# A change to a kernel

A Trainium2 kernel in Tile. Each change is traced through the code before it is run; then its result is given, and at the end why.

## The inputs

From the reference program:

~~~python
D_MODEL = 1024
BATCH = 1
SEQ = 512
DEPTH = 1
DEC_BATCH = 1
DEC_SEQ = 64
PAST_LEN = 256
CHUNK = 64
Q_BLOCK = 128
EPS = 1e-6
SSD_HEADS = 8
SSD_HEAD_DIM = 64
SSD_WIDTH = SSD_HEADS * SSD_HEAD_DIM
SSD_GROUPS = 2
D_STATE = 128
CONV_W = 4
CONV_DIM = SSD_WIDTH + 2 * SSD_GROUPS * D_STATE
MLA_HEADS = 8
QK_NOPE = 64
QK_ROPE = 32
V_HEAD = 64
Q_LORA = 256
KV_LORA = 128
MLA_WIDTH = MLA_HEADS * V_HEAD
ROPE_BASE = 10000.0
MIX_WIDTH = SSD_WIDTH + MLA_WIDTH
S_Z = SSD_WIDTH
S_XBC = S_Z + CONV_DIM
S_DT = S_XBC + SSD_HEADS
S_Q = S_DT + Q_LORA
IN_PROJ = S_Q + KV_LORA + QK_ROPE
D_FF = -(-(8 * D_MODEL) // (3 * 256)) * 256
kernel_name = "hybrid_ssd_mla_streaming_step"
~~~

The reference program's inputs, by name, type and shape:

~~~text
x_prompt: float32 [1, 512, 1024]
x_sample: float32 [1, 64, 1024]
cache_mla_ckv: float32 [1, 1, 256, 128]
cache_mla_krope: float32 [1, 1, 256, 32]
state_ssm: float32 [1, 1, 8, 64, 128]
state_conv: float32 [1, 1, 3, 1024]
w_in: float32 [1, 1024, 1960]
w_uq: float32 [1, 256, 768]
w_uk: float32 [1, 128, 8, 64]
w_uv: float32 [1, 128, 8, 64]
w_out: float32 [1, 1024, 1024]
norm_mix: float32 [1, 1024]
q_norm: float32 [1, 256]
kv_norm: float32 [1, 128]
ssd_norm: float32 [1, 512]
conv_w: float32 [1, 4, 1024]
conv_b: float32 [1, 1024]
dt_bias: float32 [1, 8]
a_log: float32 [1, 8]
d_skip: float32 [1, 8]
norm_ffn: float32 [1, 1024]
w_gate: float32 [1, 1024, 2816]
w_up: float32 [1, 1024, 2816]
w_down: float32 [1, 2816, 1024]
norm_final: float32 [1024]
~~~

## The kernel

This version passes the check below. Parts that the changes do not touch are left out, as marked.

~~~python
from contextlib import ExitStack
import numpy as np
import concourse.bacc as bacc
import concourse.bass as bass
import concourse.tile as tile
from concourse import mybir
from concourse.bass_utils import run_bass_kernel_spmd
from concourse._compat import with_exitstack
F32 = mybir.dt.float32
F32R = mybir.dt.float32r
AF = mybir.ActivationFunctionType
ALU = mybir.AluOpType
AX = mybir.AxisListType.X
PSUM = bass.MemoryType.PSUM
DRAM = bass.MemoryType.DRAM
P = 128
D = 1024
KT = D // P
TP, TS = 512, 64
T = TP + TS
TH = T // 2
PAST = 256
NKEY = T + PAST
H = 8
LQ, LKV = 256, 128
NOPE, ROPE, HD = 64, 32, 64
DFF = 2816
FT = DFF // P
FH = FT // 2
EPS = 1e-6
SCALE = (NOPE + ROPE) ** -0.5
UPW = 3 + TP + 3 + TS
LAST = 18
BLOCKS = tuple(range(0, LAST - 1, 4))
C_NM, C_NF, C_NL, C_QN, C_KN, C_SN = 0, 8, 16, 24, 26, 27
C_CW, C_CB, C_DS, C_DB, C_AL, C_N = 31, 63, 71, 75, 83, 91
WT_XBC, WT_Z = 0, 8
SM_M = 48
ORDER_CONV = "c3 c6 D c0 c2 U K R c4 c1 c5 c7 Q"
ORDER_SSD = "z0 a4 e4 b4 a0 z2 z1 s4 e0 a1 e1 z3 b0 P g4 s0 a2 g0 b1 s1 v0 v1 e2 a3 e3 g1 p0 b2 q00 k00 k01 q01 p1 k11 s2 b3 s3 g3 g2 k10 q10"
ORDER_ATT = "q11 N S03 y0 y1 y2 S01 S02 S00 S04 S13 y3 T00 X t0 S12 S11 T02 T01 F0 S14 p2 q20 V0 k20 k21 q21 S23 S10 W0 p3 T11 S24 S22 q30 F2 T12 T10 S21 k30 q31 k31 F3 S20 t1 V1 W1 S33 S32 T20 S30 t2 T21 T22 S34 V2 W2 T32 S31 F4 F5 F7 T31 T30 t3 F6 W3 V3"
ORDER_FFN = "O0 O1 Q0 G0 O2 x0 O3 Q1 Q3 O5 x1 Q2 O4 Q4 O6 x2 O7 Q5 x3 Q7 Q6"
@with_exitstack
def hybrid_layer_kernel(ctx: ExitStack, tc: tile.TileContext, a, o):
    nc = tc.nc
    pe, act, dve, pool, sp = nc.tensor, nc.scalar, nc.vector, nc.gpsimd, nc.sync
    def open_pool(name, **kw):
        p = tc.tile_pool(name=name, reuse_waits="tile", **kw)
        return p, p.__enter__()
    def close(p):
        p.__exit__(None, None, None)
    cst = ctx.enter_context(tc.tile_pool(name="cst", bufs=1))
    tpool = ctx.enter_context(tc.tile_pool(name="tpool", bufs=7))
    wpool = ctx.enter_context(tc.tile_pool(name="wpool", bufs=8))
    midp = ctx.enter_context(tc.tile_pool(name="midp", bufs=1))
    cpool = ctx.enter_context(tc.tile_pool(name="cpool", bufs=5))
    a_, apool = open_pool("apool", bufs=4)
    y_, ypool = open_pool("ypool", bufs=4, side="right")
    dpool = ctx.enter_context(tc.tile_pool(name="dpool", bufs=1, space=DRAM))
    psA_, psA = open_pool("psA", bufs=2, space=PSUM)
    def slot(pl, tag, name, **kw):
        return pl.tile([P, 2, T], F32, tag=tag, name=name, **kw)
    def tmp(name, w=T):
        return tpool.tile([P, UPW], F32, tag="t", name=name)[:, :w]
    def halves(ap):
        return ap.rearrange("p (a b) -> p a b", a=2)
    par = cst.tile([P, C_N], F32, name="par")
    act.dma_start(par, a["par"])
    act.preload_act_table_set("natural_log_exp_and_others")
    ident = cst.tile([P, P], F32, name="ident")
    upper = cst.tile([P, P], F32, name="upper")
    ones = cst.tile([P, P], F32, name="ones")
    pool.memset(ones, 1.0)
    epsb = cst.tile([P, 1], F32, name="epsb")
    pool.memset(epsb, EPS)
    nepsb = cst.tile([P, 1], F32, name="nepsb")
    pool.memset(nepsb, -0.5 * EPS)
    def col(c):
        return par[:, c : c + 1]
    wout, win = [wpool], [wpool]
    def wslot(wp, name, dt=F32):
        return wp.tile([P, 1024], dt, tag="w", name=name)
    def split_weights(raw, name, wp=None):
        n = raw.shape[1]
        hi, lo = (wslot(wp or wout[0], f"{z}_{name}", F32R)[:, :n] for z in ("wh", "wl"))
        act.copy(hi, raw)
        dve.tensor_tensor(lo, raw, hi.bitcast(F32), ALU.subtract)
        return hi, lo
    def weights(src, n, name):
        raw = wslot(win[0], f"wr_{name}")
        sp.dma_start(raw[:, :n], src)
        return split_weights(raw[:, :n], name)
    def product(ps, terms, n, start=True, stop=True, m=P):
        last = len(terms) - 1
        for k, ((whi, wlo), (xhi, xlo)) in enumerate(terms):
            for i, (w, x) in enumerate(((whi, xhi), (whi, xlo), (wlo, xhi))):
                for hf in range(2):
                    pe.matmul(
                        ps[:m, hf, :n], w, x[:, hf * n : (hf + 1) * n],
                        start=start and k == 0 and i == 0, stop=stop and k == last and i == 2,
                    )
    def wk(w, k, m=P):
        return tuple(z[:, k * m : (k + 1) * m] for z in w)
    def hilo(s):
        r = s.bitcast(F32R)
        return r[:, 0], r[:, 1]
    def split_scaled(s, src, g):
        act.activation(s.bitcast(F32R)[:, 0], src, AF.Copy if g is None else AF.Identity, scale=1.0 if g is None else g)
        if g is None:
            dve.tensor_tensor(s.bitcast(F32R)[:, 1], src, s[:, 0], ALU.subtract)
        else:
            dve.scalar_tensor_tensor(s.bitcast(F32R)[:, 1], src, g, s[:, 0], ALU.mult, ALU.subtract)
    def sum_squares(ssq, src, first):
        if first:
            act.activation(ssq, src, AF.Square)
        else:
            q = tmp("sq", src.shape[1])
            act.activation(q, src, AF.Square)
            dve.tensor_tensor(ssq, ssq, q, ALU.add)
    def mm_tile(name):
        return psA.tile([P, 2, 512], F32, tag="mm", name=name)
    def channel_sums(ssq, ps):
        for hf in range(2):
            pe.matmul(ps[:, hf, :TH], ones, ssq[:, hf * TH : (hf + 1) * TH], start=True, stop=True)
        return ps
    def norm_steps(R, src, n, view=lambda z: z, eps=True):
        w = R.shape[1] if len(R.shape) == 2 else T
        y0, nv, u = (view(tmp(f"nr_{z}", w)) for z in "yvu")
        def first():
            act.activation(y0, src, AF.Ln, scale=1.0 / n, bias=epsb if eps else 0.0)
            dve.tensor_scalar(nv, src, -0.5 / n, -0.5 * EPS if eps else 0.0, ALU.mult, ALU.add)
            act.activation(y0, y0, AF.Exp, scale=-0.5)
            act.activation(u, y0, AF.Square)
        def second():
            dve.tensor_tensor(u, u, nv, ALU.mult)
            dve.scalar_tensor_tensor(R, u, 1.5, y0, ALU.add, ALU.mult)
        return first, second, nv
    def norm_half(R, src, n, view=lambda z: z):
        first, second, nv = norm_steps(R, src, n, view)
        first()
        second()
        return nv
    def norm_factor(R, ps, n):
        norm_half(halves(R), ps[:, :, :TH], n, halves)
    NF = 3
# ... lines 146 to 149 left out
    R1 = cst.tile([P, T], F32, name="R1")
    R1h = halves(R1)
    pss = [psS.tile([P, 2, 512], F32, name=f"ps_first{i}") for i in range(2)] + [mm_tile("ps_first2")]
# ... lines 153 to 155 left out
    xsd, bc, sz = (midp.tile([P, 4, T], F32, tag=z, name=z) for z in ("xsd", "bc", "sz"))
    xrs = []
    for k in range(KT):
# ... lines 159 to 161 left out
        wr = st.tile([P, NF * P], F32, tag="raw", name=f"wr_first{k}", bufs=KT)
        wh = st.tile([P, NF * P], F32R, tag="hi", name=f"wh_first{k}")
        wl = st.tile([P, NF * P], F32R, tag="lo", name=f"wl_first{k}")
# ... lines 165 to 178 left out
    ckv = ckp.tile([P, 2, NKEY], F32R, name="ckv")
    krall = ckp.tile([ROPE, NKEY], F32, name="krall")
    qk_, qkp = open_pool("qkp", bufs=1, side="right")
    qk_bufs = [
        (qkp.tile([100, 2, T], F32, name=f"qs{i}"), qkp.tile([100, 2, NKEY], F32, name=f"ks{i}")) for i in range(2)
# ... lines 184 to 210 left out
    def small_ps(tag, name):
        return psb.tile([P, 512], F32, tag=tag, name=name)
    def norm_ps():
        return psb.tile([P, 2, 512], F32, tag="nm", name="ps_norm", bufs=1)
    def steps(order, **do):
        for z in order.split():
            do[z[0]](*(int(i) for i in z[1:]))
    def in_tile(t, m=P):
        w = weights(a["w_in"][t][:, : KT * m], KT * m, f"in{t}")
        ps = mm_tile(f"ps_in{t}")
        product(ps, [(wk(w, k, m), xs[k]) for k in range(KT)], TH, m=m)
        return ps[:m, :, :TH]
    k1, k2, kr1, kr2, kt, qt0, qt1 = (
        rotp.tile([P, T], F32, name=z) for z in ("k1", "k2", "kr1", "kr2", "kt", "qt0", "qt1")
    )
    wsm = rotp.tile([P, KT, SM_M], F32, name="w_small")
# ... lines 227 to 236 left out
        cols = slice(hf * TH, (hf + 1) * TH)
# ... lines 238 to 258 left out
    NCH = 5
    NC8 = NCH * H
    g1 = lambda name, w=NC8: ckp.tile([P, w], F32, name=name)
    ch = lambda z: z.rearrange("p (c h) -> p c h", h=H)
    dt, e, s1, qq, acc = g1("dt"), g1("sp_e"), g1("sp_s"), g1("sp_q"), g1("sp_a")
    ea, dA, cum, ncum = g1("ea", H), g1("dA"), g1("cum"), g1("ncum")
    cumT = ckp.tile([NC8, P], F32, name="cumT")
    cumD = dpool.tile([NC8, P], F32, name="cumD")
    def step_sizes():
        pdt = small_ps("sc", "ps_dt")
        for c in range(NCH):
            n = P if c < 4 else TS
            pe.transpose(pdt[:n, c * 24 : c * 24 + 24], k1[0:24, c * P : c * P + n], ident[:24, :24])
        pool.memset(dt, 0.0)
        dv = pdt[:, : 24 * NCH].rearrange("p (c h) -> p c h", h=24)[:, :, 16:24]
        dve.tensor_copy(ch(dt)[:, :4], dv[:, :4])
# ... lines 275 to 278 left out
        act.preload_act_table_set("exp_and_others")
        dve.tensor_scalar(s1, e, 2.0, None, ALU.add)
        dve.reciprocal(s1, s1)
        dve.tensor_tensor(s1, s1, e, ALU.mult)
        dve.tensor_tensor(qq, s1, s1, ALU.mult)
        dve.tensor_scalar(acc, qq, 1.0 / 15, None, ALU.mult)
        for d in (13, 11, 9, 7, 5, 3):
            dve.scalar_tensor_tensor(acc, acc, 1.0 / d, qq, ALU.add, ALU.mult)
        dve.scalar_tensor_tensor(acc, acc, 1.0, s1, ALU.add, ALU.mult)
        dve.tensor_scalar(dt, dt, 0.0, None, ALU.max)
        dve.scalar_tensor_tensor(dt, acc, 2.0, dt, ALU.mult, ALU.add)
        pool.memset(dt[TS:, 4 * H :], 0.0)
        act.activation(ea, par[:, C_AL : C_AL + H], AF.Exp)
        dve.scalar_tensor_tensor(ch(dA), ch(dt), -1.0, ea.unsqueeze(1).to_broadcast([P, NCH, H]), ALU.mult, ALU.mult)
    def step_sums():
        pcum = small_ps("sc", "ps_cum")
        pe.matmul(pcum[:, :NC8], upper, dA, start=True, stop=True)
        dve.tensor_copy(cum, pcum[:, :NC8])
        dve.tensor_scalar(ncum, pcum[:, :NC8], -1.0, None, ALU.mult)
    def step_rows():
        pct = small_ps("sc", "ps_cumT")
        pe.transpose(pct[:NC8, :P], cum, ident)
        dve.tensor_copy(cumT, pct[:NC8, :P])
        pool.dma_start(cumD, cumT)
    hcw = cst.tile([P, 40], F32, name="hcw")
    dve.tensor_scalar(hcw, par[:, C_CW : C_CW + 40], 0.5, None, ALU.mult)
    hist = cst.tile([P, 8, 3], F32, name="hist")
    sp.dma_start(hist, a["state_convT"])
    nconv = cst.tile([P, 8, 6], F32, name="nconv")
    def conv_tile(t):
        ps = in_tile(WT_XBC + t)
        up = tmp(f"up{t}", UPW)
        pool.memset(up[:, 0:3], 0.0)
        act.copy(up[:, 3 + TP : 6 + TP], hist[:, t])
        dve.tensor_tensor(up[:, 3 : 3 + TH], ps[:, 0], R1[:, :TH], ALU.mult)
        dve.tensor_tensor(up[:, 3 + TH : 3 + TP], ps[:, 1, : TP - TH], R1[:, TH:TP], ALU.mult)
        dve.tensor_tensor(up[:, 6 + TP :], ps[:, 1, TP - TH :], R1[:, TP:], ALU.mult)
        pool.tensor_copy(nconv[:, t, 0:3], up[:, TP : TP + 3])
        pool.tensor_copy(nconv[:, t, 3:6], up[:, UPW - 3 :])
        n = UPW - 3
        acc = tmp(f"cacc{t}", n)
# ... lines 320 to 327 left out
    def k_rope():
        kr = (kr1, kr2)
        c16, s16 = cs[0:16, 0], cs[0:16, 1]
        for i, (f, g, op) in enumerate(((c16, s16, ALU.subtract), (s16, c16, ALU.add))):
            dve.tensor_tensor(kr[i][0:16], k1[0:16], f, ALU.mult)
            dve.tensor_tensor(kt[0:16], k2[0:16], g, ALU.mult)
            dve.tensor_tensor(kr[i][0:16], kr[i][0:16], kt[0:16], op)
            pool.dma_start(krall[i * 16 : i * 16 + 16, :T], kr[i][0:16])
        pool.dma_start(krall[:, T:], a["cache_kropeT"])
        pool.dma_start(o["kropeT"], krall[:, :T])
    rrp = []
    def q_rope():
        w = weights(a["w_uqr"], 512, "uqr")
        rr = []
        for i in range(2):
            ps = mm_tile(f"ps_qr{i}")
            product(ps, [(wk(w, 2 * i + k), cqn[k]) for k in range(2)], TH)
            rr.append(ps[:, :, :TH])
        c0, c1 = halves(cs[:, 0]), halves(cs[:, 1])
        s = slot(cpool, "c", "rrp")
        for i, (f, g, u, op) in enumerate(((c0, c1, qt0, ALU.subtract), (c1, c0, qt1, ALU.add))):
            dve.tensor_tensor(halves(s[:, i]), rr[0], f, ALU.mult)
            dve.tensor_tensor(halves(u), rr[1], g, ALU.mult)
            dve.tensor_tensor(s[:, i], s[:, i], u, op)
        rrp.append(s)
    steps(ORDER_CONV, c=conv_tile, D=step_sizes, U=step_sums, K=k_rope, R=step_rows, Q=q_rope)
    close(rw_)
    close(rot_)
    win[0] = wpool
    close(psB_)
    close(psA_)
    psQ_, psq = open_pool("psQ", bufs=3, space=PSUM)
    psH_, psh = open_pool("psH", bufs=2, space=PSUM)
    def bank(tag, name):
        return (psq if tag == "sc" else psh).tile([P, 512], F32, tag=tag, name=name, bufs={"sc": 3, "pp": 3, "hm": 2}[tag])
    def product_halves(terms, n, name, evac, hfs=(0, 1)):
        for hf in hfs:
            ps = bank("hm", f"{name}_{hf}")
            cols = slice(hf * n, (hf + 1) * n)
            for k, ((whi, wlo), (xhi, xlo)) in enumerate(terms):
                for i, (w, x) in enumerate(((whi, xhi), (whi, xlo), (wlo, xhi))):
                    pe.matmul(
                        ps[:, :n], w, x[:, cols], start=k == 0 and i == 0, stop=k == len(terms) - 1 and i == 2,
                    )
            evac(ps[:, :n], cols)
    def z_tile(t):
        w = weights(a["w_in"][WT_Z + t], 1024, f"z{t}")
        zh, th = tmp(f"zh{t}"), tmp(f"zt{t}")
        def evac(ps, cols):
            dve.scalar_tensor_tensor(zh[:, cols], ps, 0.5, R1[:, cols], ALU.mult, ALU.mult)
        product_halves([(wk(w, k), xs[k]) for k in range(KT)], TH, f"ps_z{t}", evac)
        act.activation(th, zh, AF.Tanh)
        dve.scalar_tensor_tensor(sz[:, t], th, 1.0, zh, ALU.add, ALU.mult)
    ssd_, sd = open_pool("ssd", bufs=2, side="right")
    hs = sd.tile([P, 512], F32, tag="hT", name="h_s0", bufs=3)
    sp.dma_start(hs, a["state_ssmT"])
    half, pre = {}, {}
    hT = {4: hs, 0: None}
    def chunk_a(c):
        L = P if c < 4 else TS
        t0 = c * P
        tk = slice(t0, t0 + L)
        cb = sd.tile([P, H, P], F32, tag="cumb", name=f"cumb{c}")
        sp.dma_start(cb, cumD[c * H : c * H + H].unsqueeze(0).to_broadcast([P, H, P]))
        el = sd.tile([P, H], F32, tag="el", name=f"el{c}")
        act.activation(el, cb[:, :, L - 1], AF.Exp)
        ecp = sd.tile([P, 4, P], F32, tag="ecp", name=f"ecp{c}")
        for j in range(2):
            src = cumD[c * H : c * H + H].rearrange("(a b) l -> a b l", b=2)[:, j]
            sp.dma_start(ecp[64 * j : 64 * j + 64], src.unsqueeze(0).to_broadcast([64, 4, P]))
        px = bank("sc", f"ps_x{c}")
        for t in range(4):
            pe.transpose(px[:L, t * P : t * P + P], xsd[:, t, tk], ident)
        xdt = sd.tile([P, 512], F32, tag="xdt", name=f"xdt{c}")
# ... lines 402 to 409 left out
        bt = sd.tile([P, 256], F32, tag="bt", name=f"bt{c}")
        act.copy(bt[:L], pb[:L, :256])
        half[c] = L, tk, cb, ecp, el, xdt, pb, bt
    def chunk_e(c):
        L, tk, cb, ecp, el, xdt, pb, bt = half.pop(c)
        pool.affine_select(
            out=cb[:L, :, :L], in_=cb[:L, :, :L], pattern=[[0, H], [1, L]], compare_op=ALU.is_ge, fill=-1e30,
            base=0, channel_multiplier=-1,
        )
        E = sd.tile([P, H, P], F32, tag="E", name=f"E{c}")
# ... lines 420 to 422 left out
        xw = sd.tile([P, 512], F32, tag="xw", name=f"xw{c}")
# ... lines 424 to 433 left out
    def chunk_b(c):
        L, tk, ecp, el, xdt, bt, xw, wts = pre[c]
        yv = xsd[:, :, tk]
        py = bank("pp", f"ps_y{c}")
# ... lines 438 to 444 left out
        for t in range(4):
            dve.scalar_tensor_tensor(
                xsd[:, t, tk], xsd[:, t, tk], col(C_DS + t), py[:, t * P : t * P + L], ALU.mult, ALU.add,
            )
        if hT[c] is not None:
            pi = bank("pp", f"ps_i{c}")
            for p in range(4):
# ... lines 452 to 454 left out
    def chunk_s(c):
# ... lines 456 to 460 left out
        hn = sd.tile([P, 512], F32, tag="hT", name=f"h_{c}", bufs=3)
        if h is None:
            act.copy(hn, pst)
        else:
            hv = lambda z: z.rearrange("p (h q) -> p h q", h=H)
            dve.tensor_tensor(hv(hn), hv(h), el.unsqueeze(2).to_broadcast([P, H, HD]), ALU.mult)
            dve.tensor_tensor(hn, hn, pst, ALU.add)
# ... lines 468 to 473 left out
    def gate(c):
        L = P if c < 4 else TS
        tk = slice(c * P, c * P + L)
        yv = xsd[:, :, tk]
        dve.tensor_tensor(yv, yv, sz[:, :, tk], ALU.mult)
        q = tmp(f"ysq{c}", 4 * L).rearrange("p (t l) -> p t l", t=4)
        act.activation(q, yv, AF.Square)
        ps = bank("pp", f"ps_g{c}")[:, :L]
        for t in range(4):
            pe.matmul(ps, ones, q[:, t], start=t == 0, stop=t == 3)
        act.copy(ssy[:, tk], ps)
    KTILES = [(i * P, P) for i in range(4)] + [(TP, TS), (T, P), (T + P, P)]
# ... lines 486 to 500 left out
    def pair_proj(p):
# ... lines 502 to 507 left out
        if p < 2:
            sp.dma_start(ks[64:96], krall.unsqueeze(1).to_broadcast([ROPE, 2, NKEY]))
        def evac_q(ps, cols):
            for j in range(2):
                (dve.tensor_copy if j else act.copy)(qs[0:64, j, cols], ps[64 * j : 64 * j + 64])
        def evac_k(ps, cols):
            for j in range(2):
                act.copy(ks[0:64, j, cols], ps[64 * j : 64 * j + 64])
# ... lines 516 to 520 left out
    def table():
        act.preload_act_table_set("natural_log_exp_and_others")
    pairs = dict(p=pair_proj, q=lambda p, hf: qk_steps[p][0](hf), k=lambda p, hf: qk_steps[p][1](hf))
    steps(ORDER_SSD, z=z_tile, a=chunk_a, e=chunk_e, b=chunk_b, s=chunk_s, g=gate, v=v_tiles, P=table, **pairs)
    sp.dma_start(o["convT"], nconv)
    close(ssd_)
    att_, ap_ = open_pool("att", bufs=1, side="right")
    prs, pts = {}, {}
    def soft(p, i, scs, nk):
        n = len(scs)
        mx = ap_.tile([P, 2], F32, tag="mx", name="mx", bufs=4)
        sm = ap_.tile([P, 2], F32, tag="sm", name="sm", bufs=4)
        pr = ap_.tile([P, n, nk], F32, tag=f"pr{i}", name=f"pr_{p}_{i}", bufs=2)
# ... lines 534 to 537 left out
        for j in range(n):
            if j:
                act.activation(pr[:, j], pr[:, j], AF.Identity, scale=sm[:, j : j + 1])
            else:
                dve.tensor_scalar(pr[:, j], pr[:, j], sm[:, j : j + 1], None, ALU.mult)
        prs[p, i] = pr
    def scores(p, i):
# ... lines 545 to 559 left out
    SBLOCKS = ((0, 0, TS), (1, TS, P), (2, TS + P, P))
    def turn(p, b0):
        bs = ((0,), (1,), (2, 3))[b0]
        w = sum(4 - b for b in bs) * P
        pt = ap_.tile([P, 2, w], F32, tag=f"pt{bs[0]}", name=f"pt{p}_{bs[0]}")
        for j in range(2):
            pp, k = bank("pp", f"ptp{p}_{bs[0]}_{j}"), 0
            for b in bs:
                pts[p, b, j] = pt[:, j, k : k + (4 - b) * P]
                for i in range(b, 4):
                    pe.transpose(pp[:, k : k + P], prs[p, i][:, j, b * P : b * P + P], ident)
                    k += P
            (dve.tensor_copy if j else act.copy)(pt[:, j], pp[:, :w])
    def turn_s(p):
        pt = ap_.tile([P, 3 * P], F32, tag="pts", name=f"pts{p}")
        pp = bank("pp", f"ptp{p}_s")
        for b, k0, kn in SBLOCKS:
            pe.transpose(pp[:kn, b * P : b * P + P], prs[p, 4][:, 0, k0 : k0 + kn], ident)
        act.copy(pt[:TS, :P], pp[:TS, :P])
        dve.tensor_copy(pt[:, P : 3 * P], pp[:, P : 3 * P])
        pts[p, 4] = pt
    def cat(p, pv, q):
        if p not in ocs:
            ocs[p] = slot(cpool, "c", f"cat_o{p}")
        o = ocs[p]
        act.copy(o.bitcast(F32R)[:, 0, q], pv)
        dve.tensor_tensor(o.bitcast(F32R)[:, 1, q], pv, o[:, 0, q], ALU.subtract)
    def values(p):
        pv = bank("pp", f"pv{p}")
        for b in range(4):
            for j in range(2):
                h = 2 * p + j
                pe.matmul(
                    pv[64 * j : 64 * j + 64, b * P :], V[b][:, h * HD : (h + 1) * HD], pts[p, b, j],
                    start=b == 0, stop=True, skip_group_check=b > 0,
                )
        cat(p, pv, slice(0, TP))
    def values_s(p):
        pv = bank("pp", f"pvs{p}")[:, :TS]
        for b, k0, kn in SBLOCKS:
            for j in range(2):
                h = 2 * p + j
                pe.matmul(
                    pv[64 * j : 64 * j + 64], V[4 + b][:kn, h * HD : (h + 1) * HD],
                    pts[p, 4][:kn, b * P + j * TS : b * P + j * TS + TS], start=b == 0, stop=b == 2,
                )
        cat(p, pv, slice(TP, T))
    w_o, begun = {}, set()
    def out_tile(hfs, t):
        terms = []
        for hf in hfs:
            if (hf, t // 2) not in w_o:
                w_o[hf, t // 2] = weights(a["w_out"][hf, t // 2], 1024, f"out{hf}_{t}")
            w = tuple(z[:, t % 2 * 512 : t % 2 * 512 + 512] for z in w_o[hf, t // 2])
            x = cat_y if hf == 0 else [hilo(ocs[k]) for k in range(4)]
            terms += [(wk(w, k), x[k]) for k in range(4)]
        begun.add(t)
        def evac(ps, cols):
            dve.tensor_tensor(x2[t][:, cols], ps, x2[t][:, cols], ALU.add)
        product_halves(terms, TH, f"ps_o{hfs[-1]}_{t}", evac)
    cat_y, x2, x2t = [], [], []
    Ry = tmp("Ry")
    def norm_y():
        for hf in range(2):
            cols = slice(hf * TH, (hf + 1) * TH)
            norm_half(Ry[:, cols], ssy[:, cols], 512)
    def cat_tile(t):
        dve.scalar_tensor_tensor(xsd[:, t], xsd[:, t], col(C_SN + t), Ry, ALU.mult, ALU.mult)
        s = slot(ypool, "a1", f"cat_y{t}")
        split_scaled(s, xsd[:, t], None)
        cat_y.append(hilo(s))
    def load_x2():
        for i2, tag in enumerate(("bc", "sz")):
            z = midp.tile([P, 4, T], F32, tag=tag, name=f"x2_{i2}")
            sp.dma_start(z, a["xT"][:, 4 * i2 : 4 * i2 + 4])
            x2t.append(z)
            x2.extend(z[:, j] for j in range(4))
    ocs = {}
    steps(
        ORDER_ATT, g=gate, N=norm_y, y=cat_tile, X=load_x2, S=scores, T=turn, t=turn_s, V=values, W=values_s,
        F=lambda t: out_tile((0,), t), **pairs,
# ... lines 641 to 645 left out
    w2pool = ctx.enter_context(tc.tile_pool(name="w2pool", bufs=10, reuse_waits="tile"))
    xop = ctx.enter_context(tc.tile_pool(name="xop", bufs=1, reuse_waits="tile"))
    fz = midp.tile([P, 4, T], F32, tag="xsd", name="fz")
# ... lines 649 to 652 left out
    def x_operands(kp):
        last = len(xops) == 3
        if last:
            close(y_)
            pl = ctx.enter_context(tc.tile_pool(name="xop_last", bufs=1, reuse_waits="tile"))
        z = (pl if last else xop).tile([P, 2, 7, TH], F32, name=f"xop{kp}")
        zr = z.bitcast(F32R)
        e, d, t13, t24 = (tmp(f"xv{kp}_{i}").rearrange("p (a b) -> p a b", a=2) for i in range(4))
        for i, v in enumerate((e, d)):
            act.activation(v, halves(x2[2 * kp + i]), AF.Identity, scale=col(C_NF + 2 * kp + i))
        dve.tensor_tensor(t13[:, 0], e[:, 1], e[:, 0], ALU.subtract)
        dve.tensor_tensor(t13[:, 1], e[:, 1], d[:, 1], ALU.subtract)
        dve.tensor_tensor(t24[:, 0], d[:, 1], t13[:, 0], ALU.subtract)
        dve.tensor_tensor(t24[:, 1], d[:, 0], t24[:, 0], ALU.subtract)
        for v, r in ((e[:, :1], XB11), (d, XB21), (t13, XT1), (t24, XT2)):
            r = slice(r, r + v.shape[1])
            act.copy(zr[:, 0, r], v)
            dve.tensor_tensor(zr[:, 1, r], v, z[:, 0, r], ALU.subtract)
        xops[kp] = zr
    def gu_weights(f):
        return block_weights(*(a["w_gu"][f, :, i] for i in range(2)), f"gu{f}", lambda z: z.rearrange("p (e b m) -> e p b m", e=2, m=P))
    def down_weights(f, h):
        ts, n = (slice(4 * h, 4 * h + 4), 4) if h is not None else (slice(0, KT), 2)
        src = a["w_down"][ts, :, f * P : (f + n) * P].rearrange("(t i) k c -> i k t c", i=2)
        return block_weights(src[0], src[1], f"db{f}_{h}", lambda z: z.rearrange("p (b e m) -> e p b m", e=2, m=P))
    def halves_of(z):
        return z.rearrange("p (e b m) -> e p b m", e=2, m=P)
    def block_weights(src1, src2, name, blocks):
        n = len(gu_dma)
        sums = dve
        r2, r1, s1, s2 = (wslot((w2pool, wpool)[n > 0], f"{name}_{z}") for z in range(4))
        shaped = lambda z: z if len(src1.shape) == 2 else z.rearrange("p (t c) -> p t c", t=src1.shape[1])
        sp.dma_start(shaped(r2), src2)
        gu_dma.append(sp.dma_start(shaped(r1), src1).ins)
        l, r = ((lambda z, i=i: (blocks if z is r1 or z is r2 else halves_of)(z)[i]) for i in range(2))
        sums.tensor_tensor(l(s1), l(r2), r(r2), ALU.add)
        sums.tensor_tensor(l(s2), l(r2), l(r1), ALU.subtract)
        sums.tensor_tensor(r(s1), l(s1), l(r1), ALU.subtract)
        sums.tensor_tensor(r(s2), r(r1), r(s1), ALU.subtract)
        a22 = wslot(w2pool, f"{name}_a22", F32R)
        act.copy(l(a22), r(r2))
        out = {"A22": (l(a22), r(a22))}
        for names, w in (("A11", "A12"), r1), (("S1", "S2"), s1), (("S3", "S4"), s2):
            hi, lo = split_weights(w, f"{name}_{names[0]}", wp=w2pool)
            for i, z in enumerate(names):
                out[z] = tuple((blocks if w is r1 else halves_of)(y)[i] for y in (hi, lo))
        dve.tensor_tensor(r(a22), r(r2), l(a22).bitcast(F32), ALU.subtract)
        return out
    w_gu, squared, gu_dma = {}, [], []
    held, blocks, fz2, wpair = {}, [], [], [None]
    def square(t):
        sum_squares(ss2, x2[t], not squared)
        squared.append(t)
    def prefetch(f):
        w_gu[f] = gu_weights(f)
    def last_out(t):
        hfs = (1,) if t in begun else (0, 1)
        if t == 6:
            with tc.issue_after(gu_dma[0]):
                out_tile(hfs, t)
        else:
            out_tile(hfs, t)
    steps(ORDER_FFN, G=prefetch, O=last_out, Q=square, x=x_operands)
    KPS = tuple(int(z[1]) for z in ORDER_FFN.split() if z[0] == "x")
    PRODUCTS = (("A11", XB11), ("A12", XB21), ("S4", XB22), ("A22", XT4), ("S1", XT1), ("S2", XT2), ("S3", XT3))
    def block_product(ps, w, i, kps=KPS, first=True, last=True, onto=False):
        n, xi = PRODUCTS[i - 1]
        for kp in kps:
            (whi, wlo), x = (z[:, kp] for z in w[n]), xops[kp][:, :, xi]
            for j, (p, q) in enumerate(((whi, x[:, 0]), (whi, x[:, 1]), (wlo, x[:, 0]))):
                pe.matmul(
                    ps, p, q, start=not onto and first and kp == kps[0] and j == 0,
                    stop=onto or (last and kp == kps[-1] and j == 2), skip_group_check=onto,
                )
    def fbank(tag, name):
        return bank(tag, name)[:, :TH]
    prod = {}
    ss3 = ctx.enter_context(tc.tile_pool(name="ss3pool", bufs=1, reuse_waits="tile")).tile([P, T], F32, name="ss3")
    HC = [slice(hf * TH, (hf + 1) * TH) for hf in range(2)]
    def combine(i, ps, g, u):
        gl, gr, ul, ur = g[:, :TH], g[:, TH:], u[:, :TH], u[:, TH:]
        if i == 1:
            act.copy(gl, ps)
            return
        for out, other in {6: ((ul, gl),), 2: ((gl, gl),), 5: ((ur, ul),), 3: ((gr, ur),), 7: ((ur, ur), (ul, ul)), 4: ((ul, ul),)}[i]:
            dve.tensor_tensor(out, other, ps, ALU.add)
    ORDER = (1, 6, 2, 5, 3, 7, 4)
    def gu_first():
# ... lines 741 to 746 left out
        for ps, i in zip(b, ORDER):
            block_product(ps, w, i, KPS[3:], False)
            combine(i, ps, g, u)
        for hf in range(2):
            ps = fbank("hm", "ps_n2")
            pe.matmul(ps, ones, ss2[:, hf * TH : (hf + 1) * TH], start=True, stop=True)
            cols = HC[hf]
            nv = norm_half(R2[:, cols], ps, D)
            act.mul(ss3[:, cols], nv, -2.0 * D * EPS / P)
        act.preload_act_table_set("silu_and_others")
        dve.tensor_tensor(g, g, R2, ALU.mult)
        finish(f, g, u)
    def finish(f, g, u):
        act.activation(g, g, AF.Silu)
        dve.tensor_tensor(u, u, g, ALU.mult)
        if f < LAST:
            return paired(f, u)
        s = slot(cpool, "c", f"pr{f}")
        split_scaled(s, u, None)
        prod[f] = hilo(s)
    def gu_steps(f):
        w = w_gu.pop(f) if f in w_gu else gu_weights(f)
        g, u = tmp(f"g{f}"), tmp(f"u{f}")
        gl, gr, ul, ur = g[:, :TH], g[:, TH:], u[:, :TH], u[:, TH:]
        x, y, z = fbank("sc", f"ps_x{f}"), fbank("pp", f"ps_y{f}"), fbank("pp", f"ps_z{f}")
        def m1():
            block_product(x, w, 1)
            act.copy(y, x)
        def m6():
            block_product(x, w, 6, onto=True)
            act.copy(ul, x)
        def m7():
            block_product(z, w, 7)
            act.copy(ur, z)
        def m2():
            block_product(y, w, 2, onto=True)
            dve.tensor_tensor(gl, y, R2[:, :TH], ALU.mult)
        def m5():
            block_product(x, w, 5, onto=True)
            dve.tensor_tensor(ur, x, ur, ALU.add)
        def m4():
            block_product(z, w, 4, onto=True)
            dve.tensor_tensor(ul, z, ul, ALU.add)
        def m3():
            block_product(x, w, 3, onto=True)
            dve.tensor_tensor(gr, x, R2[:, TH:], ALU.mult)
            finish(f, g, u)
        return m1, (m4, m3), (m6, m7, m2, m5)
    wout[0] = w2pool
    def paired(f, u):
        held[f] = u
        k = (f - BLOCKS[0]) % 4
        if k == 3 or f == 1:
            pair(f)
# ... lines 801 to 822 left out
    def down_steps(fs, w, t, b, by_dma=True):
# ... lines 824 to 826 left out
        B, C = (tmp(f"d{i}{fs[0]}_{t}") for i in "bc") if by_dma else (None, None)
        def sums(ps, i, onto=False):
            name, xi = PRODUCTS[i - 1]
            for k, q in enumerate(qs):
                whi, wlo = (z[:, b + k] for z in w[name])
                o = q[xi]
                for j, (l, r) in enumerate(((whi, o[:, 0]), (whi, o[:, 1]), (wlo, o[:, 0]))):
                    pe.matmul(
                        ps, l, r, start=not onto and k == 0 and j == 0, stop=onto or (k == n - 1 and j == 2), skip_group_check=onto,
                    )
        def out(v, cols, ps):
            if by_dma:
                act.copy(v[:, cols], ps)
            else:
                y = x2[t + 1][:, cols]
                dve.tensor_tensor(y, ps, y, ALU.add)
        def add_to(t, v):
            if by_dma:
                pool.dma_start(x2[t], v, accum_op=ALU.add)
        def m1():
            sums(x, 1)
            act.copy(y, x)
        def m6():
            sums(x, 6, True)
            out(B, HC[0], x)
        def m7():
            sums(z, 7)
            out(C, HC[1], z)
        def m2():
            sums(y, 2, True)
            dve.tensor_tensor(x2[t][:, :TH], y, x2[t][:, :TH], ALU.add)
        def m5():
            sums(x, 5, True)
            out(B, HC[1], x)
            add_to(t + 1, B)
        def m4():
            sums(z, 4, True)
            out(C, HC[0], z)
            add_to(t + 1, C)
        def m3():
            sums(x, 3, True)
            dve.tensor_tensor(x2[t][:, TH:], x, x2[t][:, TH:], ALU.add)
        return m1, (m4, m3), (m6, m7, m2, m5)
    def down_blocks(fs, h, late):
# ... lines 871 to 887 left out
        return late
    def down_half(ps, terms, cols, first=True, last=True):
        for k, ((whi, wlo), (xhi, xlo)) in enumerate(terms):
            for i, (w, x) in enumerate(((whi, xhi), (whi, xlo), (wlo, xhi))):
                pe.matmul(
                    ps, w, x[:, cols], start=first and k == 0 and i == 0, stop=last and k == len(terms) - 1 and i == 2,
                )
    CUTS = (*BLOCKS, LAST, FT)
    PARTS = tuple(range(i, j) for i, j in zip(CUTS, CUTS[1:]))
    gu_first()
    fz2.append(midp.tile([P, 4, T], F32, tag="xsd", name="fz2"))
# ... lines 899 to 914 left out
    NL = len(prev)
    wd = [weights(a["w_dlast"][i], 1024, f"dl{i}") for i in range(NL)]
    def last_terms(t):
        return [(wk(wd[(t * NL + k) // KT], (t * NL + k) % KT), prod[f]) for k, f in enumerate(prev)]
# ... lines 919 to 921 left out
    def lbank(tag, name, i):
        return bank(tag, name)[:, : parts[i].stop - parts[i].start]
    def add(t, i, ps):
        y = x2[t][:, parts[i]]
        dve.tensor_tensor(y, ps, y, ALU.add)
    def gain(t, i):
        y = x2[t][:, parts[i]]
        act.activation(y, y, AF.Identity, scale=col(C_NL + t))
    def outs(i, t, r, rp):
        y = x2[t][:, parts[i]]
        if t == KT - 1:
            dve.scalar_tensor_tensor(y, y, col(C_NL + t), r, ALU.mult, ALU.mult)
        elif t in POOLS[i]:
            pool.tensor_tensor(y, y, rp, ALU.mult)
        else:
            dve.tensor_tensor(y, y, r, ALU.mult)
    SENDS = ((2, sp), (3, act), (4, sp), (5, act), (0, sp), (6, act), (7, sp), (1, act))
    def send(i, t, n, q):
        q.dma_start(o["yT"][:, t : t + n, parts[i]], x2t[t // 4][:, t % 4 : t % 4 + n, parts[i]])
    POOLS = ((0, 1), (0, 1))
    ORDERS = ((0, 4, 1, 5, 2, 3, 6, 7), (0, 2, 3, 1, 4, 5, 6, 7))
    OUTS = {3: (0, 1), 4: (2, 3, 4), 5: (5, 6), 6: (7,)}
    ps = [lbank(tag, f"ps_l0_{t}", 0) for t, tag in enumerate(("hm", "hm", "sc", "pp"))]
    for t in range(4):
        down_half(ps[t], last_terms(t)[:-1], parts[0], True, False)
    for t in range(KT):
# ... lines 948 to 958 left out
        if t in (0, 2, 4):
            pool.tensor_tensor(ss3[:, parts[0]], ss3[:, parts[0]], z, ALU.add)
        elif t == KT - 1:
            for z in (sql[:, parts[0]], z):
# ... lines 963 to 967 left out
    NP = 4
    def packed(ps, x, start, stop):
        for hf in range(2):
            pe.matmul(ps[64 * hf : 64 * hf + 64, :W2], ones[:, :64], x[:, hf * W2 : (hf + 1) * W2], start=start, stop=stop)
    def done(i, r, rp):
        for k, t in enumerate(ORDERS[i]):
            yield lambda: outs(i, t, r, rp)
    with tc.manual_schedule(engines={pe.engine, dve.engine, pool.engine, act.engine}):
        pn0, pn1 = lbank("sc", "ps_n3_0", 0), bank("pp", "ps_n3_1")
        first, second, _ = norm_steps(pn0, pn0, D, eps=False)
        q = []
        sent = [set(), set()]
        def out(i, k, r, rp):
            t = ORDERS[i][k]
            outs(i, t, r, rp)
            sent[i].add(t)
            if i == 0 and t ^ 1 in sent[i]:
                send(i, t & 6, 2, sp)
        for t in range(KT):
            p = lbank(("hm", "sc", "pp")[t % 3], f"ps_l1_{t}", 1)
# ... lines 988 to 992 left out
            if t == 2:
                second()
                act.copy(R3[:, parts[0]], pn0)
            q.append(tmp("sq", W1))
            act.activation(q[t], x2[t][:, parts[1]], AF.Square)
            if t < KT - 1:
                gain(t, 1)
            for k in {0: (), 1: (1, 0)}.get(t, (t,) if t < NP else ()):
                pool.tensor_tensor(ss3[:, parts[1]], ss3[:, parts[1]], q[k], ALU.add)
            for k in OUTS.get(t, ()):
                out(0, k, pn0, R3[:, parts[0]])
# ... lines 1004 to 1007 left out
        first, second, _ = norm_steps(Rp, pn1[:, :W2], D, eps=False)
# ... lines 1009 to 1011 left out
        for _ in range(7):
            pe.matmul(warm[:, :P], ones, ones, start=True, stop=True)
        pr1 = [lbank("sc", f"ps_r3_{z}", 1) for z in range(2)]
        for z in pr1:
            for hf in range(2):
                row = ident[:, 64 * hf : 64 * hf + 1].to_broadcast([P, P])
                pe.matmul(z[:, hf * W2 : (hf + 1) * W2], row, Rp, start=True, stop=True)
        act.copy(R3[:, parts[1]], pr1[1])
        for k in range(KT):
            out(1, k, pr1[0], R3[:, parts[1]])
# ... lines 1022 to 1026 left out
def _places(text):
    for z in text.split():
        a, _, b = z.partition("-")
        yield from range(int(a), int(b or a) + 1)
def issue_in_order(tc, nc):
    engines = {"PE": nc.tensor, "DVE": nc.vector, "ACT": nc.scalar, "POOL": nc.gpsimd, "SP": nc.sync}
    info = mybir.DependencyInfo(mybir.DependencyClass.NoSync, mybir.DependencyReason.DATA)
    for name, text in ISSUE.items():
        made = [i for i in nc.cur_bb.bb.instructions if i.engine == engines[name].engine]
        order = list(_places(text))
        for a, b in zip(order, order[1:]):
            tc.add_manual_dep(made[b], made[a].name, info, reason="issue order")
ISSUE = {
    "PE": """
0-7 20 14-15 8-10 21-25 11 16-19 32-43 56 12-13 26-31 44-45 57-61 74-75 50-55 68-73 76-79 92 46-49 62-64 86-91 104-105
65-67 80-85 98-102 93-97 110-115 128-129 106-109 122-125 134-135 103 116-120 130-133 148-151 121 136-141 126-127
142-147 152-171 174 270-271 175-177 272-274 178-187 172-173 188-269 275-370 373-420 371 421-468 372 469-601 613-636
602-612 637 641-644 638-640 657-659 665-688 660 689-736 661-662 737-760 771-794 663-664 645-652 763-766 653-656
795-818 767-770 761-762 819-826 859-861 833-836 862-864 827-832 865-866 837-839 867 880-883 840 868-870 841 845-852
871-873 853-856 874-879 842-843 904-906 857-858 884-887 907-909 844 888 910-912 892-903 889-891 913-915 925-934
916-921 935 939-940 922-924 936-938 949-957 964-965 941 966 945-948 967-969 942-944 970-971 958-963 972-974 976-979
975 987-988 980 984-985 1003 991-993 981-983 986 1015 1004-1006 989 994-995 1016-1021 996 1007-1014 1022-1026
1029-1034 997 1043-1045 990 1000-1002 998-999 1046-1054 1035-1042 1027-1028 1059-1060 1055 1075-1092 1056-1058
1093-1104 1121-1123 1065-1067 1124 1061-1062 1071-1072 1063-1064 1130-1132 1068-1070 1125-1129 1073 1133-1156
1105-1108 1074 1229-1237 1119-1120 1238 1241 1239-1240 1242-1252 1157 1111-1114 1109-1110 1253-1264 1158 1176
1265-1276 1115-1118 1159-1161 1177-1179 1162-1175 1277-1285 1289-1290 1180-1183 1188-1189 1184-1187 1205-1206
1190-1192 1227 1193-1198 1291-1297 1199-1201 1228 1202-1204 1286-1288 1207-1223 1318-1319 1224-1226 1298-1317
1330-1333 1342-1343 1348-1355 1344-1347 1320-1329 1334-1341 1356-1558 1560-1571 1559
""",
    "DVE": """
48 1 0 2-4 7 5-6 10 9 8 11 13 12 15 14 16-17 19 30 18 20 23 22 49 21 24 58 25 85 26-29 31-33 35 67 36 34 106 37 68-69
105 38 107-108 39 109-110 94 40 44 41 82 42 70 50-52 71 43 53 72 54 73 55 74 59-61 56 75 62-63 76 64 86 77 112 87 78
88 121 65-66 79-80 89 57 90 81 91 95 83 96-97 84 130 98-100 113 93 114-115 139 45 103 116-117 148 92 104 118 102 122
111 47 123-124 119-120 125-127 131-133 46 134 155 135 101 136 129 140-141 138 142 149 152 143 150 144 153 151 154 145
128 170 147 157 159 156 178 174 171-172 146 160-162 175 137 187 173 169 176 180 158 188 163 206 183 164-166 215 167
181 177 189 182 168 190 195 184 179 191-194 224 196-197 185-186 204 207-208 198-199 210 200-203 209 214 205 288
211-212 216-217 225 220 218-219 213 222 226 221 227 233 228 223 234 229-232 235-236 245-246 237 255 294 247 256 248
259 239 260 257-258 263 240 264 261 241-242 262 267 238 243 265 244 266 270 268 249 251 271 269 250 253 274 252 254
275 277 289 278 290 276 279 295 282 287 286 297 280 272 307 283 291 317 273 284 292 281 298 318 299 285 316 319 293
302-303 300 296 309 306 326 362 304 327 312-313 308 328 363 323 310 305 301 311 314 322 329 367 324 330 364 320 315
365 336 325 337 321 331 333 366 341 340 338 332 334 346 345 342 335 339 344 349 352 358 343 350 377 359 347 351 368
353 360 354 361 356 355 348 357 369-373 376 374 390 375 382 378 383-384 389 379 385-387 380 397 405 381 388 391 394
393 398 395 392 399 401 420 396 402-403 400 406 404 408 407 412 409-410 417 414 418 416 413 421 411 423 422 419
424-425 428 426-427 415 431 429 432-433 430 434 438 436 435 437 442 439 443 441 440
""",
    "ACT": """
0-5 8 6-7 11 10 9 13 12 16 14-15 19 17-18 21 20 24 23 40 22 44 25-26 52 27-31 56 32-36 50 48 41 49 60 42-43 45-46 51
47 64 53 37 68 54-55 57-58 72 59 61 38-39 62 76 63 65-66 77 67 69-71 92 73-75 79 78 90 81-82 94 87 80 83 86 104 84
88-89 85 100 93 96 116 102 101 97 99 103 98 126 105 108 95 107 91 113-114 110 156 122 115 163 117 109 111 106 112 119
139 127 135 134 140 128 141 138 137 136 124 120-121 123 129 143 130 210 131 151 132-133 149 147 150 145 148 154 152
146 125 144 158-159 142 157 153 155 118 160 212 161-162 164-165 170 172 171 166 168 180-181 169 186 174 187 175 189
176 167 190 177 192 173 178-179 193 188 195 194 182 196 183 200 191 184 197 208 185 199 227 201-202 213 215-216 203
217-218 209 205 219 234 198 206 204 211 220 214 207 233 221 240-241 223 228 243-244 242 226 271 222 224 229 235 231
230 225 272 237-239 236 245 251 246 252 248 278 247 255 254 249-250 232 257-259 256 261 253 262-264 268-270 260
265-267 273-276 284 277 280-282 285 293 287 283 279 286 288 291 289 302 290 292 294-296 298 300 297 301 303-304 299
305-307 309-310 308 312 311 316-317 313 315 314
""",
    "POOL": """
0-3 7 18 28 4 8 5 9 6 10 26-27 11 29 12-17 20-22 19 23-25 31 30 32-42 53 55 57 59 54 56 58 60 43-52 61-68
""",
    "SP": """
11-14 16 15 18 17 19-20 22 21 25 24 39 23 37 26 40 33 38 41-43 34 44 32 45 81 46-48 57 64 79 59 58 56 62 61 65 63 60
83 70 74 67 69 68 71 78 80 88 73 75 72 66 89 77 76 82 86 90-92 87 93 100 103 101-102 104-105
""",
}
def _tables():
    inv = (1.0 / (10000.0 ** (np.arange(0, ROPE, 2, dtype=np.float32) / np.float32(ROPE)))).astype(np.float32)
    pos = np.concatenate([np.arange(TP), PAST + np.arange(TS)]).astype(np.float32)
    ang = (pos[None, :] * inv[:, None]).astype(np.float32)
    cs = np.stack([np.cos(ang), np.sin(ang)], axis=1).astype(np.float32)
    return np.tile(cs, (H, 1, 1))
def _layout(v):
    c = np.ascontiguousarray
    f = lambda n: np.asarray(v[n])
    ins = {}
    x = np.concatenate([f("x_prompt")[0], f("x_sample")[0]], axis=0)
    ins["xT"] = c(x.T.reshape(KT, P, T).transpose(1, 0, 2))
    w = f("w_in")[0]
    z0, x0, d0, q0, k0 = 0, 512, 1536, 1544, 1800
    def tile_k(cols):
        m = cols.shape[1]
        r = np.zeros((P, KT * P), cols.dtype)
        r[:, : KT * m] = cols.reshape(KT, P, m).transpose(1, 0, 2).reshape(P, KT * m)
        return r
    sm = np.zeros((D, SM_M), w.dtype)
# ... lines 1112 to 1126 left out
    r1 = wq[..., NOPE : NOPE + 16].reshape(2, P, P)
    r2 = wq[..., NOPE + 16 :].reshape(2, P, P)
    ins["w_uqr"] = c(np.concatenate([r1[0], r1[1], r2[0], r2[1]], axis=1))
    ins["w_uv"] = c(f("w_uv")[0].reshape(LKV, H * HD))
    ins["w_out"] = c(f("w_out")[0].reshape(2, 4, P, 4, 2, P).transpose(0, 3, 2, 4, 1, 5).reshape(2, 4, P, 1024))
    g = f("w_gate")[0].reshape(KT, P, FT, P).transpose(2, 1, 0, 3)
    u = f("w_up")[0].reshape(KT, P, FT, P).transpose(2, 1, 0, 3)
    eo = lambda z: np.concatenate([z[:, :, 0::2].reshape(FT, P, 512), z[:, :, 1::2].reshape(FT, P, 512)], axis=2)
    ins["w_gu"] = c(np.stack([eo(g), eo(u)], axis=2))
    dl = f("w_down")[0].reshape(FT, P, KT, P)[LAST:]
# ... lines 1137 to 1141 left out
    ins["state_convT"] = c(f("state_conv")[0, 0].T.reshape(8, P, 3).transpose(1, 0, 2))
    chan = lambda z: z.reshape(-1, P).T
    ins["par"] = c(np.concatenate([
        chan(f("norm_mix")[0]), chan(f("norm_ffn")[0]), chan(f("norm_final")), chan(f("q_norm")[0]),
# ... lines 1146 to 1148 left out
        np.tile(f("dt_bias")[0], (P, 1)), np.tile(f("a_log")[0], (P, 1)),
# ... lines 1150 to 1154 left out
_OUTS = {
    "yT": (P, KT, T), "ckvT": (LKV, T), "kropeT": (ROPE, T), "ssm_pT": (P, 512), "ssm_sT": (P, 512), "convT": (P, 8, 6),
}
def kernel(**inputs):
    ins = _layout(inputs)
    nc = bacc.Bacc("TRN2", target_bir_lowering=False, num_devices=1)
    a = {n: nc.dram_tensor(f"in_{n}", z.shape, mybir.dt.from_np(z.dtype), kind="ExternalInput").ap() for n, z in ins.items()}
    o = {n: nc.dram_tensor(f"out_{n}", s, F32, kind="ExternalOutput").ap() for n, s in _OUTS.items()}
# ... lines 1163 to 1167 left out
    conv = g["convT"].transpose(2, 1, 0).reshape(6, 8 * P)
    ssm = lambda z: z.T.reshape(1, 1, H, HD, P)
    return tuple(np.ascontiguousarray(z) for z in (
        y[None, :TP], y[None, TP:],
        g["ckvT"].T[None, None, :TP], g["kropeT"].T[None, None, :TP], ssm(g["ssm_pT"]), conv[None, None, :3],
        g["ckvT"].T[None, None, TP:], g["kropeT"].T[None, None, TP:], ssm(g["ssm_sT"]), conv[None, None, 3:],
    ))
~~~

## The check

Each version is built for the chip and then run in the instruction-level simulator with its race detector on. The run must end, and the outputs must be finite and agree with the reference within bounds. A version can fail by a data race, a semaphore race, a deadlock, NaN or inf, wrong values, a read of memory that it has not written, or a refusal by the build. The simulator fills memory that was never written with NaN and refuses most reads of bytes that still belong to an earlier tile. Tile gives a tile its slot at its first write; tiles of one tag take their slots in the order in which the code first writes them, while other ready work may be reordered; a deadlock over slots is found when the kernel is built.

## Change 1, to the kernel above

~~~diff
--- before.py
+++ after.py
@@ -32,6 +32,8 @@
 UPW = 3 + TP + 3 + TS
 LAST = 18
 BLOCKS = tuple(range(0, LAST - 1, 4))
+SUMS_BY_DMA = ('gu0', 'gu1', 'gu2', 'gu3', 'gu4')
+SEEDED = (4, 5, 6, 7)
 C_NM, C_NF, C_NL, C_QN, C_KN, C_SN = 0, 8, 16, 24, 26, 27
 C_CW, C_CB, C_DS, C_DB, C_AL, C_N = 31, 63, 71, 75, 83, 91
 WT_XBC, WT_Z = 0, 8
@@ -360,14 +362,18 @@
     psH_, psh = open_pool("psH", bufs=2, space=PSUM)
     def bank(tag, name):
         return (psq if tag == "sc" else psh).tile([P, 512], F32, tag=tag, name=name, bufs={"sc": 3, "pp": 3, "hm": 2}[tag])
-    def product_halves(terms, n, name, evac, hfs=(0, 1)):
+    def product_halves(terms, n, name, evac, hfs=(0, 1), base=None):
         for hf in hfs:
             ps = bank("hm", f"{name}_{hf}")
             cols = slice(hf * n, (hf + 1) * n)
+            onto = base is not None
+            if onto:
+                act.copy(ps[:, :n], base[:, cols])
             for k, ((whi, wlo), (xhi, xlo)) in enumerate(terms):
                 for i, (w, x) in enumerate(((whi, xhi), (whi, xlo), (wlo, xhi))):
                     pe.matmul(
-                        ps[:, :n], w, x[:, cols], start=k == 0 and i == 0, stop=k == len(terms) - 1 and i == 2,
+                        ps[:, :n], w, x[:, cols], start=not onto and k == 0 and i == 0,
+                        stop=onto or (k == len(terms) - 1 and i == 2), skip_group_check=onto,
                     )
             evac(ps[:, :n], cols)
     def z_tile(t):
@@ -616,7 +622,10 @@
         begun.add(t)
         def evac(ps, cols):
             dve.tensor_tensor(x2[t][:, cols], ps, x2[t][:, cols], ALU.add)
-        product_halves(terms, TH, f"ps_o{hfs[-1]}_{t}", evac)
+        if 1 in hfs and t in SEEDED:
+            product_halves(terms, TH, f"ps_o{hfs[-1]}_{t}", lambda ps, cols: act.copy(x2[t][:, cols], ps), base=x2[t])
+        else:
+            product_halves(terms, TH, f"ps_o{hfs[-1]}_{t}", evac)
     cat_y, x2, x2t = [], [], []
     Ry = tmp("Ry")
     def norm_y():
@@ -685,7 +694,11 @@
         sp.dma_start(shaped(r2), src2)
         gu_dma.append(sp.dma_start(shaped(r1), src1).ins)
         l, r = ((lambda z, i=i: (blocks if z is r1 or z is r2 else halves_of)(z)[i]) for i in range(2))
-        sums.tensor_tensor(l(s1), l(r2), r(r2), ALU.add)
+        if name in SUMS_BY_DMA:
+            sp.dma_start(s1[:, :512], src2[:, :512])
+            pool.dma_start(s1[:, :512], src2[:, 512:], accum_op=ALU.add)
+        else:
+            sums.tensor_tensor(l(s1), l(r2), r(r2), ALU.add)
         sums.tensor_tensor(l(s2), l(r2), l(r1), ALU.subtract)
         sums.tensor_tensor(r(s1), l(s1), l(r1), ALU.subtract)
         sums.tensor_tensor(r(s2), r(r1), r(s1), ALU.subtract)
@@ -1051,7 +1064,7 @@
 1105-1108 1074 1229-1237 1119-1120 1238 1241 1239-1240 1242-1252 1157 1111-1114 1109-1110 1253-1264 1158 1176
 1265-1276 1115-1118 1159-1161 1177-1179 1162-1175 1277-1285 1289-1290 1180-1183 1188-1189 1184-1187 1205-1206
 1190-1192 1227 1193-1198 1291-1297 1199-1201 1228 1202-1204 1286-1288 1207-1223 1318-1319 1224-1226 1298-1317
-1330-1333 1342-1343 1348-1355 1344-1347 1320-1329 1334-1341 1356-1558 1560-1571 1559
+1330-1333 1342-1343 1348-1355 1344-1347 1320-1329 1334-1341 1356-1427
 """,
     "DVE": """
 48 1 0 2-4 7 5-6 10 9 8 11 13 12 15 14 16-17 19 30 18 20 23 22 49 21 24 58 25 85 26-29 31-33 35 67 36 34 106 37 68-69
@@ -1065,9 +1078,7 @@
 275 277 289 278 290 276 279 295 282 287 286 297 280 272 307 283 291 317 273 284 292 281 298 318 299 285 316 319 293
 302-303 300 296 309 306 326 362 304 327 312-313 308 328 363 323 310 305 301 311 314 322 329 367 324 330 364 320 315
 365 336 325 337 321 331 333 366 341 340 338 332 334 346 345 342 335 339 344 349 352 358 343 350 377 359 347 351 368
-353 360 354 361 356 355 348 357 369-373 376 374 390 375 382 378 383-384 389 379 385-387 380 397 405 381 388 391 394
-393 398 395 392 399 401 420 396 402-403 400 406 404 408 407 412 409-410 417 414 418 416 413 421 411 423 422 419
-424-425 428 426-427 415 431 429 432-433 430 434 438 436 435 437 442 439 443 441 440
+353 360 354 361 356 355 348 357 369-373 376 374-375 378-381
 """,
     "ACT": """
 0-5 8 6-7 11 10 9 13 12 16 14-15 19 17-18 21 20 24 23 40 22 44 25-26 52 27-31 56 32-36 50 48 41 49 60 42-43 45-46 51
@@ -1078,15 +1089,14 @@
 176 167 190 177 192 173 178-179 193 188 195 194 182 196 183 200 191 184 197 208 185 199 227 201-202 213 215-216 203
 217-218 209 205 219 234 198 206 204 211 220 214 207 233 221 240-241 223 228 243-244 242 226 271 222 224 229 235 231
 230 225 272 237-239 236 245 251 246 252 248 278 247 255 254 249-250 232 257-259 256 261 253 262-264 268-270 260
-265-267 273-276 284 277 280-282 285 293 287 283 279 286 288 291 289 302 290 292 294-296 298 300 297 301 303-304 299
-305-307 309-310 308 312 311 316-317 313 315 314
+265-267 273-277 279
 """,
     "POOL": """
 0-3 7 18 28 4 8 5 9 6 10 26-27 11 29 12-17 20-22 19 23-25 31 30 32-42 53 55 57 59 54 56 58 60 43-52 61-68
 """,
     "SP": """
 11-14 16 15 18 17 19-20 22 21 25 24 39 23 37 26 40 33 38 41-43 34 44 32 45 81 46-48 57 64 79 59 58 56 62 61 65 63 60
-83 70 74 67 69 68 71 78 80 88 73 75 72 66 89 77 76 82 86 90-92 87 93 100 103 101-102 104-105
+83 70 74 67 69 68 71 78 80 88 73 75 72 66 89 77 76 82 86 90-92 87 93 100
 """,
 }
 def _tables():
~~~

### Trace

**Step 1. The hunks.**
- `SUMS_BY_DMA` and `SEEDED`: two constants.
- `product_halves`: new `base`. When it is given, ScalarE writes `ps[:, :n]` (tag "hm", 2 banks) and the matmuls run with `start=False`.
- `out_tile`: for t in 4..7 with half 1, base is `x2[t]` and evacuation is an ACT copy instead of a DVE add.
- `block_weights`: for gu0..gu4, `s1[:, :512]` is filled by an SP DMA and a Pool accumulating DMA.
- `ISSUE`: PE ends at 1427, DVE at 381, ACT at 279, SP at 100; POOL stays at 68.

**Step 2. Which calls are seeded.**
`last_out` gives `(1,)` if t is in `begun`. `ORDER_ATT` has F0 F2 F3 F4 F5 F7 F6, so only t=1 gets `(0, 1)`. The F calls pass `(0,)`, so `1 in hfs` is false. Seeded are O5, O4, O6, O7. At that time `x2[t]` holds x plus the half 0 product. Seed + half 1 product, copied back to `x2[t][:, cols]`, is the old sum. No term is added twice.

**Step 3. Do the written-bits let the seed survive?**
The Trainium skill's PSUM page says a ScalarE write does not touch the bits; a matmul without `first_mm` adds where the bit is set and overwrites where it is clear. So the bits of columns 0..287 over all 128 partitions must be set in both hm banks. The printed hm writers before O5 are `product_halves` calls writing `ps[:, :n]` over 128 partitions. O0, O1, O2, O3 come before O5: eight tiles, each with `start=True` on its first matmul and n = TH = 288. The flag clears the bank, and the same matmul sets columns 0..287. Both banks of the tag go through such tiles. O5_0 is the first seeded one: its first matmul (k=0, i=0) has `start=False`, finds set bits and adds. Nothing clears them before O5_1, O4_0 and so on up to O7_1, because those never use `start=True`. Half tiles lie at column 0 each time, whatever `cols` is. The seed survives.

**Step 4. Order and legality in the seeded bank.**
ACT reads SBUF fp32 and writes PSUM fp32: a 4-byte write, legal. 288 × 4 = 1152 bytes fits a 2048-byte bank. PE then writes the tile ACT wrote, and ACT reads it back: each is a dependency through one tile, which Tile orders with semaphores. `base[:, cols]` is read before the evacuation writes the same columns, ordered through the matmuls; half 1 touches columns 288..575. The group flags are `start=False, stop=True, skip_group_check=True`, the form `block_product` uses with `onto`. The first write of the hm tile moves from PE to ACT, but the order of tiles within the tag stays that of the code. Could ACT hold a slot whose predecessor needs ACT later? The predecessor O5_0 is evacuated by an ACT copy that precedes O4_0's seed in code, and slot waits follow that order; no cycle appears.

**Step 5. The values of `s1`.**
For gu names `src2 = a["w_gu"][f, :, 1]`, [128, 1024]. `blocks` is "p (e b m) -> e p b m" with e=2, so `l(r2)` is columns 0..511 and `r(r2)` is 512..1023. `halves_of(s1)` has the same split. Old: l(s1) = r2[:, :512] + r2[:, 512:]. New: src2[:, :512], plus src2[:, 512:]. They agree. Down-projection blocks are named "db...", with a different layout and 3-D source; they are not in the tuple and stay on DVE.

**Step 6. Legality and order of the two DMAs.**
The Trainium skill's DMA page ties accumulate to GpSimd's queue; `pool.dma_start(..., accum_op=ALU.add)` is there, fp32 on both sides. The same page warns that an accumulate beside another access of the same bytes loses data unless the earlier DMA's semaphore is waited for. Both write `s1[:, :512]`, a write-after-write on one tile, so Tile puts a full completion wait before the accumulate. `r(s1)` and the split read after it as tracked dependencies. Each destination element is named once per DMA. The sources are external inputs nobody writes.

**Step 7. Slots of tag "w".**
Allocation is unchanged: r2, r1, s1, s2, in w2pool (10) for gu0 and wpool (8) afterwards. First-write order was r2, r1, s1, s2; it still is, only s1's first writer is SP. gu0 takes r2, r1, s1, s2, a22 and five of six hi/lo tiles, ten in all; the eleventh needs r2, r1 or s1 released, and r1 and s1 are released by their own splits, as before. Could SP stall on s1 of gu3, for instance? It waits for a wpool slot released by an earlier block's splits, which need DMAs already ahead on SP, the Pool accumulate, and PE progress. The Pool accumulate waits on the SP DMA in front of it. No backward edge shows. Lifetime of s1 starts slightly earlier, but the count is equal.

**Step 8. Do the issue indices still name the same instructions?**
New ACT, SP and Pool instructions shift later indices, so the cut points matter. PE: O0 has 24 matmuls and O1 48, so 1356 + 72 = 1428; the list ends at 1427. All eight O tiles make 7·24 + 48 = 216 = 1571 − 1355, matching the old end. DVE from G0 on, old: G0 8, the O tiles O2..O7 15 (three weight splits plus twelve adds), four x of 8 = 32, seven Q adds 7: 62. 443 − 62 = 381, the new end. ACT from Q0 on, old: 8 squares, G0 4, three splits, 4·6 = 24: 39; 317 − 39 = 278, so 279 is Q0's square, just before G0. SP: G0 2 and three weight loads make 5; 105 − 5 = 100. POOL: the first new Pool DMA lies past 68.
So every kept index lies before the first altered instruction.

**Step 9. Are the shortened chains complete and acyclic?**
DVE tail "376 374-375 378-381": 377 stands earlier, and 382 and above are gone. The old tail visited 376, 374, 375, 378, 379, 380, 381 in that order. ACT has 278 earlier and keeps 277 before 279. PE keeps 1356..1427 ascending. Each list is the old one restricted, so it adds no edge contradicting the old consistent order. The later work is left to the scheduler, with all data edges present. `issue_after(gu_dma[0])` for t=6 still refers to r1's DMA of gu0, appended at the same place.

**Step 10. Parts not visible.**
`pair_proj`, `v_tiles`, `gu_first`, `down_blocks` and the call of `issue_in_order` are partly or wholly left out. The counts in step 8 fit a call right after `ORDER_FFN`. Later `onto` users in `gu_steps` are on x, y and z banks of "sc" and "pp", which this change does not touch.

**Step 11. Weighing.**
No fault was found. The riskiest access is the seeded first matmul of O5; it is closed by `start=not onto and k == 0 and i == 0` in the unseeded O0..O3, which leaves the bits set over columns 0..287. Next is the accumulate into `s1`, closed by Tile's wait on the same tile. A residual risk is the scheduler's freedom after the shortened lists. The forecast is that the version passes.

Verdict before the run: it passes the check (chance of passing: 84 in 100).

### Result

The version passed the check.

## Why change 1 passed

A near version deadlocked:

~~~text
DeadlockException: Deadlock detected!
  line 1176, in kernel: with tile.TileContext(nc, schedule_with_timeline_sim=True) as tc:
~~~

From that version to this one:

~~~diff
--- before.py
+++ after.py
@@ -1065,5 +1065,5 @@
 1265-1276 1115-1118 1159-1161 1177-1179 1162-1175 1277-1285 1289-1290 1180-1183 1188-1189 1184-1187 1205-1206
 1190-1192 1227 1193-1198 1291-1297 1199-1201 1228 1202-1204 1286-1288 1207-1223 1318-1319 1224-1226 1298-1317
-1330-1333 1342-1343 1348-1355 1344-1347 1320-1329 1334-1341 1356-1558 1560-1571 1559
+1330-1333 1342-1343 1348-1355 1344-1347 1320-1329 1334-1341 1356-1427
 """,
     "DVE": """
@@ -1079,7 +1079,5 @@
 302-303 300 296 309 306 326 362 304 327 312-313 308 328 363 323 310 305 301 311 314 322 329 367 324 330 364 320 315
 365 336 325 337 321 331 333 366 341 340 338 332 334 346 345 342 335 339 344 349 352 358 343 350 377 359 347 351 368
-353 360 354 361 356 355 348 357 369-373 376 374 390 375 382 378 383-384 389 379 385-387 380 397 405 381 388 391 394
-393 398 395 392 399 401 420 396 402-403 400 406 404 408 407 412 409-410 417 414 418 416 413 421 411 423 422 419
-424-425 428 426-427 415 431 429 432-433 430 434 438 436 435 437 442 439 443 441 440
+353 360 354 361 356 355 348 357 369-373 376 374-375 378-381
 """,
     "ACT": """
@@ -1092,6 +1090,5 @@
 217-218 209 205 219 234 198 206 204 211 220 214 207 233 221 240-241 223 228 243-244 242 226 271 222 224 229 235 231
 230 225 272 237-239 236 245 251 246 252 248 278 247 255 254 249-250 232 257-259 256 261 253 262-264 268-270 260
-265-267 273-276 284 277 280-282 285 293 287 283 279 286 288 291 289 302 290 292 294-296 298 300 297 301 303-304 299
-305-307 309-310 308 312 311 316-317 313 315 314
+265-267 273-277 279
 """,
     "POOL": """
@@ -1100,5 +1097,5 @@
     "SP": """
 11-14 16 15 18 17 19-20 22 21 25 24 39 23 37 26 40 33 38 41-43 34 44 32 45 81 46-48 57 64 79 59 58 56 62 61 65 63 60
-83 70 74 67 69 68 71 78 80 88 73 75 72 66 89 77 76 82 86 90-92 87 93 100 103 101-102 104-105
+83 70 74 67 69 68 71 78 80 88 73 75 72 66 89 77 76 82 86 90-92 87 93 100
 """,
 }
~~~

It could most easily break in `ISSUE`, whose numbers are positions in each engine's instruction list. The change adds and removes instructions from G0 on, so an uncut list would bind the wrong ones. The cuts keep only positions before the first altered instruction: ACT ends at 279 (Q0's square) and DVE at 381, just before G0's `l(s1)` add.

The near version keeps the old tails. On ACT, O5 now puts a seed and an evacuation copy for each half (294-297) after its weight split at 293, so x1 moves from 294-299 to 298-303. There 299 is the `AF.Identity` that writes `d`, and 301 is the `act.copy` that reads it for `XB21`. The old tail has `297 301 303-304` and then `299`. So 301 must issue before 299 while its data needs 299: a cycle. The message, "Deadlock detected!", names no pair, so this pair is likely rather than shown. The deciding rule comes from the code: `add_manual_dep(made[b], made[a].name, ...)` acts on positions. The build gave no program.

Values hold too: unseeded O0 to O3 leave the written-bits set over columns 0 to 287, so the `start=False` matmuls add to the seed, as the PSUM skill page states.

On a chip. No chip run of this version is shown, and a pass in the simulator leaves that open.

The trace in hindsight. The forecast was right, and step 8 decided it. Recounted: DVE from G0 on 8 + 15 + 32 + 7 = 62, giving 381; ACT from Q0 on 39 instructions, 279 to 317; SP from G0 on 5, giving 100; PE for O0 and O1 24 + 48 = 72, giving 1427.

Step 10's placement of the `issue_in_order` call was a guess on left-out lines. The near version makes it unlikely: right after `ORDER_FFN` DVE would hold 444 − 9 = 435 instructions, and a list naming 443 would overrun rather than deadlock. Step 7 argued slots by reasoning about the scheduler. The result settles that doubt and step 9's for this build.

To carry over. When a change adds or removes instructions in a kernel whose issue order is given by per-engine positions, find the first altered position on each engine, and check that every kept list entry lies before it or is renumbered against the data order.
